# A change to a kernel

A Trainium2 kernel in raw Bass. Each change is traced through the code before it is run; then its result is given, and at the end why.

## The inputs

From the reference program:

~~~python
D_MODEL = 1024
BATCH = 1
SEQ = 256
DEPTH = 2
HEAD_DIM = 64
ROPE_DIM = HEAD_DIM // 4
ROPE_THETA = 500000.0
NORM_EPS = 1e-6
Q_BLOCK = 128
SCALE = HEAD_DIM ** -0.5
NEG = -1e30
FORCE = 1e9
NSA_HEADS = 5
CMP_BLOCK = 32
CMP_STRIDE = 16
CMP_HIDDEN = 128
SLC_BLOCK = 64
SLC_TOPN = 16
WIN = 512
DSA_HEADS = 5
IDX_HEADS = 8
IDX_DIM = 32
IDX_ROPE_DIM = IDX_DIM // 4
DSA_TOPK_MAX = 256
DIL_PAIRS = ((128, 1), (512, 4), (2048, 16))
DIL_HEADS_PER_GROUP = 2
DIL_HEADS = len(DIL_PAIRS) * DIL_HEADS_PER_GROUP
DIL_KEYS = DIL_PAIRS[0][0] // DIL_PAIRS[0][1] + 1
D_MIX = (NSA_HEADS + DSA_HEADS + DIL_HEADS) * HEAD_DIM
D_FF = 2816
CONV_WIDTH = 3
IN_SPLITS = (
    NSA_HEADS * HEAD_DIM,
    HEAD_DIM, HEAD_DIM,
    HEAD_DIM, HEAD_DIM,
    HEAD_DIM, HEAD_DIM,
    3 * NSA_HEADS,
    DSA_HEADS * HEAD_DIM, HEAD_DIM, HEAD_DIM,
    IDX_HEADS * IDX_DIM, IDX_DIM, IDX_HEADS,
    DIL_HEADS * HEAD_DIM, DIL_HEADS * HEAD_DIM, DIL_HEADS * HEAD_DIM,
)
DEPTH_2 = 1
def setup_inputs(seed=0):
    out = dict(first_inputs(seed))
    for name, value in second_inputs(seed + 1).items():
        if name != "x":
            out[name + "_2"] = value
    return out
def setup_inputs(seed=0):
    import zlib
    import numpy as np
    out = dict(_drawn_inputs(seed))
    spreads = {}
    factors = {'cmp_pos': 4.847,
     'conv_b': 3.905,
     'lru_b_a_2': 64.0,
     'lru_b_x_2': 52.181,
     'hgrn_norm_2': 3.982,
     'lru_conv_b_2': 4.097}
    for name, (base, spread) in spreads.items():
        noise = np.random.default_rng([zlib.crc32(name.encode()), seed]).standard_normal(out[name].shape)
        drawn = base * np.exp(spread * noise) if base else spread * noise
        out[name] = jnp.asarray(drawn.astype(out[name].dtype))
    for name, factor in factors.items():
        out[name] = (out[name] * factor).astype(out[name].dtype)
    return out
~~~

## The kernel

This version passes the check below. Parts that the changes do not touch are left out, as marked.

~~~python
from contextlib import ExitStack
from itertools import zip_longest
import numpy as np
import concourse.bass as bass
from concourse import mybir
F32 = mybir.dt.float32
F32R = mybir.dt.float32r
BF16 = mybir.dt.bfloat16
ALU = mybir.AluOpType
ACT = mybir.ActivationFunctionType
AX = mybir.AxisListType
D = 1024
L = 256
# ... lines 14 to 16 left out
CH = 2048
RAW = 4
SPL = 3
AHEAD = SPL - 1
PIECE = 256
PCOLS = 2624
# ... lines 23 to 79 left out
        self.owner, self.sem, self.n, self.at = owner, sem, 0, {}
# ... lines 81 to 95 left out
    def wait_ge(self, sem, value):
        if self.seen.get(sem.name, 0) < value:
            self.e.wait_ge(sem, value)
            self.seen[sem.name] = value
# ... lines 100 to 104 left out
def program(nc, wst, prm, msk, prm2, gains, lvl, x, out):
    ctx = ExitStack()
    with ctx:
        def sb(name, shape, dt=F32):
            return ctx.enter_context(nc.sbuf_tensor(name, shape, dt))
        def sem(name):
            return ctx.enter_context(nc.semaphore(name))
        plan = stream_plan()
        tile_at = {entry[1:5]: m for m, entry in enumerate(plan)}
# ... lines 114 to 116 left out
        raw = sb("raw", [128, RAW, CH])
        whi = sb("whi", [128, SPL, CH], F32R)
        wlo = sb("wlo", [128, SPL, CH], F32R)
        X = sb("X", [128, 2, D])
        XN = sb("XN", [128, 2, D])
        hb2 = sb("hb2", [128, 8, 2, L], F32R)
        hh, hl = hb2[:, :, 0, :], hb2[:, :, 1, :]
        prmt = sb("prmt", [128, NPRM])
        mskt = sb("mskt", [128, 9, 128], BF16)
        PQ = sb("PQ", [128, 2 * PCOLS + 22 * L])
        P = PQ[:, 0:2 * PCOLS].rearrange("p (t c) -> p t c", t=2)
        QT = PQ[:, 2 * PCOLS:].rearrange("p (j q) -> p j q", q=L)
        gb = sb("gb", [128, D])
        rl = sb("rl", [128, 2, 512])
        E = sb("E", [128, 4, 512])
        PT = sb("PT", [128, 2, 512])
# ... lines 133 to 136 left out
        gh = sb("gh", [128, 2, 2, L], F32R)
        gl = sb("gl", [128, 2, 2, L], F32R)
# ... lines 139 to 142 left out
        PB = [ctx.enter_context(nc.psum_tensor(f"pb{i}", [128, 512], F32)) for i in range(8)]
        def par(name):
            a, w = at[name]
            return prmt[:, a:a + w]
# ... lines 147 to 149 left out
        ident = par("ident")
# ... lines 151 to 167 left out
        def halves(bank):
            return PB[bank][:, :].rearrange("p (f q) -> p f q", f=2)
        half = take(8)
        nscr = [take(8), take(8)]
        norm_of = {n: nscr[i % 2] for i, n in enumerate(
            [("n1", 0), ("n2", 0), ("n1", 1), ("n2", 1), "final", "mp", "post1", "lp", "post2"])}
# ... lines 174 to 206 left out
        XN2 = [XN[:, i // 2, 512 * (i % 2):512 * (i % 2) + 512].rearrange("p (f q) -> p f q", f=2) for i in range(4)]
        xc, T_r, T_i, aa = XN2
# ... lines 209 to 214 stand in the diff
            return (mg[:, 0, :, :], mg[:, 1, :, :]) if b else (gh[:, 0, :, :], gl[:, 0, :, :])
# ... lines 216 to 219 left out
        TQ, SQ, VQ, GQ, DQ = (Queue() for _ in range(5))
# ... lines 221 to 229 stand in the diff
                "ff_low ff_cc ff_tanh gh_done gated")
        (lo_v, x_new, mean_sq, hl_done, proj1, roped, qk_v, zeroed, pos_done, scored, cmp_v, maxed, normed, selected,
# ... lines 232 to 241 stand in the diff
        order = [m for m in range(NT) if not is_raw(m)]
        nth = {m: n for n, m in enumerate(order)}
        def landed(m):
            return s_raw[m % RAW], 16 * (m // RAW + 1)
# ... lines 246 to 260 left out
        def parts(m):
            return whi[:, split_slot(m), :], wlo[:, split_slot(m), :]
# ... lines 263 to 269 left out
        def full(slot, c, scale=1.0):
# ... lines 271 to 297 left out
        LAST = len(pairs) - 1
# ... lines 299 to 321 left out
        def columns(j):
# ... lines 323 to 328 stand in the diff
            x1, x2 = view[:, :, :, 0:r2], view[:, :, :, r2:2 * r2]
# ... lines 330 to 339 left out
        def tensor_program(e):
            q = TQ
            free = [None] * 8
            def bank_free(b):
                if free[b] is not None:
                    q.wait_ge(*free[b])
            def weights_ready(m):
                q.wait_ge(*hi[m])
                q.wait_ge(*lo_of(m)[m])
            def keep_warm(n):
                q.wait_ge(*dve["warm"])
                bank_free(3)
# ... lines 352 to 357 stand in the diff
                q.wait_ge(s_prm, 16)
                for t in range(2):
                    q.wait_ge(*diag[n, t])
                    for b in range(4):
                        bank_free(b)
                        for i in range(2):
                            mm = e.matmul(PB[b][:, i * L + t * 128:i * L + t * 128 + 128],
                                          X[:, t, (2 * b + i) * 128:(2 * b + i) * 128 + 128], dg[:, t, :],
                                          start=True, stop=True)
                        mm.then_inc(*turned(n, t, b))
                for b in range(4):
                    free[b] = hl_done[n, b]
            def tokens_half(m, t, bank, k0, first, last, ready, source=lambda k: (hh[:, k, :], hl[:, k, :])):
                wh, wl = (w.rearrange("p (k c) -> p k c", k=4) for w in parts(m))
                s, o = slice(t * 128, t * 128 + 128), PB[bank][:, :]
                weights_ready(m)
                if first:
                    bank_free(bank)
                for k in range(4):
                    high, low = source(k0 + k)
                    q.wait_ge(*ready[(k0 + k) // 2])
                    e.matmul(o, high[:, s], wh[:, k, :], start=first and k == 0, stop=False)
                    e.matmul(o, high[:, s], wl[:, k, :], start=False, stop=False)
                    mm = e.matmul(o, low[:, s], wh[:, k, :], start=False, stop=last and k == 3)
                mm.then_inc(*(used(m) if t else half_used(m)))
# ... lines 383 to 416 stand in the diff
                q.wait_ge(*gl_done[m])
# ... lines 418 to 420 left out
                for t in range(2):
                    s = slice(128 * t, 128 * t + 128)
                    for k in range(2):
                        ah, al = gh[:, j % 2, k, s], gl[:, j % 2, k, s]
                        for n in range(2):
                            o = PB[DOWNB[t, n]][:, :]
                            c = slice(512 * n, 512 * n + 512)
                            e.matmul(o, ah, wh[:, k, c], start=j == 0 and k == 0, stop=False)
# ... lines 429 to 437 stand in the diff
                        free[banks[0]], free[banks[1]] = proj(l, b, 0), proj(l, b, 1)
# ... lines 439 to 464 left out
                def compress():
# ... lines 466 to 468 left out
                    for c in range(2):
                        m = tile_at[l, "c", c, 0]
                        w = raw[:, m % RAW, :].rearrange("p (j h) -> p j h", j=16)
                        q.wait_ge(*landed(m))
                        for j in range(16):
                            r = 32 * (j % 4)
# ... lines 475 to 481 stand in the diff
                q.wait_ge(*roped[l, "ik"])
# ... lines 483 to 492 left out
                evicted(1)
# ... lines 494 to 513 stand in the diff
                def part(b, k, t):
                    tokens_half(tile_at[l, "in", b, k], t, 6 + t, 4 * k, k == 0, k == 1, n1)
# ... lines 516 to 560 left out
                def turned(p):
                    for j in halves_of(p):
                        b, n = 2 + j % 2, len(segments(j)) * (jobs[j][1] + 1) * 128
                        q.wait_ge(*normed[l, j])
                        bank_free(b)
                        for c in range(0, n, 128):
                            mm = e.transpose(PB[b][:, c:c + 128], weights_at(j)[:, c:c + 128], ident)
                        mm.then_inc(*mm_pt(l, j))
                        free[b] = pt_done(j)[l, j]
# ... lines 570 to 646 left out
                def out_half(n, k, t):
                    tokens_half(tile_at[l, "out", n, k], t, OUTB[t, n], 4 * k, k == 0, k == 1, mix)
# ... lines 649 to 700 left out
                q.wait_ge(*dve[l, "last values"])
                values(7, 7)
                turned(9)
# ... lines 704 to 712 stand in the diff
                mp = [hl_done["mp", b] for b in range(4)]
                def proj(j, bank, drained):
                    by_features(tile_at[2, "in", j, 0], bank, mp)
                    free[bank] = drained
# ... lines 717 to 831 left out
                    wide(tile_at[2, "up", j, 0], (b, b + 1), lp)
                    free[b], free[b + 1] = ff_sum[2, j, 0], ff_sum[2, j, 1]
                    if j:
                        down(tile_at[2, "down", j - 1, 0], j - 1, False)
                down(tile_at[2, "down", 15, 0], 15, True)
# ... lines 837 to 839 left out
        def scalar_program(e):
            q = SQ
            def split(m):
                if m is None:
                    return
                w = plan[m][5]
                q.wait_ge(*landed(m))
                if slot_before(m) is not None:
                    q.wait_ge(*used[slot_before(m)])
                e.activation(whi[:, split_slot(m), 0:w], raw[:, m % RAW, 0:w], ACT.Copy).then_inc(*hi(m))
            def ahead(*tile):
                split(two_on(*tile))
            def square(n, ready):
                ss = norm_of[n][:, 0:4]
                for t in range(2):
                    for c in range(2):
                        q.wait_ge(*ready(t, c))
# ... lines 857 to 863 stand in the diff
                q.wait_ge(s_prm, 16)
# ... lines 865 to 872 stand in the diff
                        k = 2 * b + i
                        a = e.activation(hh[:, k, :], PB[b][:, i * L:i * L + L], ACT.Copy, scale=gain[:, k:k + 1])
                    a.then_inc(*hh_done(n, b))
            def layer(l):
# ... lines 877 to 883 stand in the diff
                    for i, (c, w, scale, copies) in enumerate(turn_pairs[n]):
                        for slot, r0, r1, rows in copies:
                            a = e.activation(QT[r1:r1 + rows, slot, :], PB[b][r0:r0 + rows, i * L:i * L + L], ACT.Copy,
                                             scale=scale)
                    a.then_inc(*qk_a(l, n))
                def indexer(t):
                    n = 128 * (t + 1)
                    q.wait_ge(*mm_idx[l, t])
                    for h in range(4):
                        if h >= 2:
                            q.wait_ge(*scored[l, t, h - 2])
                        elif t == 0:
# ... lines 896 to 905 stand in the diff
                for t in range(2):
                    q.wait_ge(*proj(l, 0, t))
                e.activation(gs, P[:, :, C_G:C_G + 15], ACT.Exp, scale=-1.0).then_inc(*gate_exp(l))
# ... lines 909 to 917 left out
                ahead(l, "in", 4, 1)
# ... lines 919 to 925 stand in the diff
                    q.wait_ge(*q.prev)
                    e.activation(lam6[1], lam6[0], ACT.Exp, scale=-1.0).then_inc(*act("lam"))
                for j in range(11):
                    ahead(l, "up", j, 0)
# ... lines 930 to 938 stand in the diff
                        q.wait_ge(*ff_glu[l, j - 1])
                    for i in range(2):
                        q.wait_ge(*(used if i else half_used)[tile_at[l, "up", 11 + j, 0]])
                        e.activation(uu[:, i, :], PB[2 + i][:, L:2 * L], ACT.Copy).then_inc(*ff_low(l, j, 2 + i))
                    q.wait_ge(*ff_conv[l, j])
                    e.activation(th[:, :, :], cc[:, :, :], ACT.Tanh, scale=0.5).then_inc(*ff_tanh(l, j))
                    q.wait_ge(*ff_glu[l, j])
                    if j >= 2:
                        q.wait_ge(*used[tile_at[l, "down", j - 2, 0]])
# ... lines 948 to 954 stand in the diff
                        k, t, hs = jobs[j]
# ... lines 956 to 959 left out
                        if k == DI and t == 0:
                            c = segment(k, hs[0], t)[0]
                            e.activation(weights_at(j)[:, 0:3 * n], PB[b][:, 0:3 * n], ACT.Exp, bias=nm[:, c:c + 1],
                                         accum_out=den[:, c:c + 1]).then_inc(*exped(l, j))
# ... lines 964 to 968 left out
                def turned(p):
                    for j in halves_of(p):
                        n = len(segments(j)) * (jobs[j][1] + 1) * 128
                        if pt_done(j) is pt_v:
                            continue
                        q.wait_ge(*mm_pt[l, j])
                        if p >= 2:
                            q.wait_ge(*mm_val[l, p - 2])
                        e.activation(turned_at(j)[:, 0:n], PB[2 + j % 2][:, 0:n], ACT.Copy).then_inc(*pt_a(l, j))
# ... lines 978 to 1029 left out
                turned(8)
                ahead(l, "out", 1, 0)
# ... lines 1032 to 1039 stand in the diff
                    for c in range(2):
                        q.wait_ge(*done(t, c))
                        e.activation(E[:, 2 * t + c, :], PB[DOWNB[t, c]][:, :], ACT.Square, scale=1.0 / 32,
                                     accum_out=ss[:, 2 * t + c:2 * t + c + 1]).then_inc(*squares(n, t, c))
# ... lines 1044 to 1047 left out
            def second_block():
# ... lines 1049 to 1148 left out
                for n, k in enumerate(BRANCHES):
                    for half in range(2):
# ... lines 1151 to 1166 left out
                        for e2 in (2 * half, 2 * half + 1) if n == 3 else ():
# ... lines 1168 to 1170 left out
                            e.activation(merged_at(e2)[0], M[:, 2 * e2:2 * e2 + 2, :], ACT.Copy,
                                         scale=0.5).then_inc(*hh_done("merged", e2))
# ... lines 1173 to 1182 left out
                        q.wait_ge(*used[tile_at[2, "down", j - 2, 0]])
                    e.activation(gh[:, j % 2, :, :], z, ACT.Copy).then_inc(*gh_done(tile_at[2, "down", j, 0]))
# ... lines 1185 to 1191 left out
        def vector_program(e):
            q = VQ
            def split(m):
                if m is None or on_pool(m):
                    return
                w = plan[m][5]
                q.wait_ge(*hi[m])
                if slot_before(m) is not None:
                    q.wait_ge(*used[slot_before(m)])
                e.tensor_tensor(wlo[:, split_slot(m), 0:w], raw[:, m % RAW, 0:w], whi[:, split_slot(m), 0:w].bitcast(F32),
                                ALU.subtract).then_inc(*lo_v(m))
            def ahead(*tile):
                split(two_on(*tile))
            def mean(n, t):
# ... lines 1206 to 1217 stand in the diff
                        k = 2 * b + i
                        v = e.scalar_tensor_tensor(hl[:, k, :], PB[b][:, i * L:i * L + L], gain[:, k:k + 1],
                                                   hh[:, k, :].bitcast(F32), ALU.mult, ALU.subtract)
                    v.then_inc(*hl_done(n, b))
            def summed(l, j, i, dst):
                if i >= 2:
# ... lines 1224 to 1238 stand in the diff
                q.wait_ge(*act["lam"])
                e.tensor_scalar(z2, z, 2.0, None, ALU.add).then_inc(*dve())
# ... lines 1241 to 1262 left out
                e.tensor_scalar(hb[:, 2:4], par("lbx"), 0.5, None, ALU.mult).then_inc(*dve("half biases"))
            def layer(l):
# ... lines 1265 to 1271 stand in the diff
                    for i, (c, w, scale, copies) in enumerate(turn_pairs[n]):
# ... lines 1273 to 1302 left out
                def select():
                    for t in range(2):
# ... lines 1305 to 1309 left out
                        if t:
# ... lines 1311 to 1319 stand in the diff
                q.wait_ge(*proj(l, 0, 0))
                q.wait_ge(*proj(l, 0, 1))
                q.wait_ge(s_prm, 16)
# ... lines 1323 to 1412 left out
                highest, divided, shares, turned, mixed = attention(l)
# ... lines 1414 to 1442 left out
                turned(5)
# ... lines 1444 to 1451 stand in the diff
                shares()
# ... lines 1453 to 1455 left out
                turned(8)
# ... lines 1457 to 1473 stand in the diff
                        ap, c = ua[:, i, :], cc[:, i, :]
# ... lines 1475 to 1486 left out
                    m = tile_at[l, "down", j, 0]
                    q.wait_ge(*gh_done[m])
                    e.tensor_tensor(gl[:, j % 2, :, :], th[:, :, :], gh[:, j % 2, :, :].bitcast(F32),
                                    ALU.subtract).then_inc(*gl_done(m))
                    if j:
# ... lines 1492 to 1500 stand in the diff
                        k, t, hs = jobs[j]
                        b, n, ns = j % 2, 128 * (t + 1), len(segments(j))
                        q.wait_ge(*mm_score[l, j])
                        if k == DI and t == 0:
                            c = columns(j)[0]
                            e.tensor_reduce(nm[:, c:c + 1], PB[b][:, 0:3 * n], AX.X, ALU.max, negate=True).then_inc(*maxed(l, j))
# ... lines 1507 to 1557 left out
                def turned(p):
                    for j in halves_of(p):
                        n = len(segments(j)) * (jobs[j][1] + 1) * 128
                        if pt_done(j) is pt_v:
                            q.wait_ge(*mm_pt[l, j])
                            q.wait_ge(*mm_val[l, p - 2])
                            e.tensor_copy(turned_at(j)[:, 0:n], PB[2 + j % 2][:, 0:n]).then_inc(*pt_v(l, j))
# ... lines 1565 to 1818 left out
                    m = tile_at[2, "down", j, 0]
# ... lines 1820 to 1835 left out
        def pool_program(e):
            q = GQ
            def split(m):
                if not on_pool(m):
                    return
                w = plan[m][5]
                q.wait_ge(*hi[m])
                if slot_before(m) is not None:
                    q.wait_ge(*used[slot_before(m)])
                for c in range(0, w, PIECE):
                    s = slice(c, c + PIECE)
                    g = e.tensor_tensor(wlo[:, split_slot(m), s], raw[:, m % RAW, s], whi[:, split_slot(m), s].bitcast(F32),
                                        ALU.subtract)
                g.then_inc(*lo_g(m))
# ... lines 1850 to 1855 left out
            def ahead_to(n0, *tile):
                n1 = min(nth[tile_at[tile]] + AHEAD, len(order) - 1)
# ... lines 1858 to 1861 left out
            for l in range(2):
# ... lines 1863 to 1866 left out
                q.wait_ge(s_prm, 16)
                rope(e, q, rt_g, pool, roped_g(l, "qb"), C_QB + 64, 8, 64, 8, "cosh", "sinh")
                m = ahead_to(m, l, "in", 3, 1)
                for t in range(2):
# ... lines 1871 to 1876 stand in the diff
            root("mp")
# ... lines 1878 to 1881 left out
            g.then_inc(*zero_g("scan"))
            m = ahead_to(m, 2, "gate", BRANCHES[2], 1)
            q.wait_ge(*mean_sq["scan"])
            e.tensor_tensor(r8, ss8, half, ALU.pow).then_inc(*powed("scan"))
# ... lines 1886 to 1888 left out
            m = ahead_to(m, 2, "down", 15, 0)
# ... lines 1890 to 1898 stand in the diff
                    if is_raw(m - RAW):
                        q.wait_ge(*mm_cmp[m - RAW])
                    else:
                        q.wait_ge(*hi[m - RAW])
# ... lines 1903 to 1914 stand in the diff
                    e.dma_start(lv[:, :, :], lvl).then_inc(s_lvl, 16)
                if m == outer:
                    q.wait_ge(*b_used["merged", 3])
                    e.dma_start(gb[:, :], gains[1]).then_inc(s_gb, 16)
                if m == ffn:
                    q.wait_ge(*x_new["post1", 1, 1])
# ... lines 1921 to 2075 left out
~~~

## The check

Each version is built for the chip and then run in the instruction-level simulator with its race detector on. The run must end, and the outputs must be finite and agree with the reference within bounds. A version can fail by a data race, a semaphore race, a deadlock, NaN or inf, wrong values, a read of memory that it has not written, or a refusal by the build. The simulator fills memory that was never written with NaN and refuses most reads of bytes that still belong to an earlier tile.

## Change 1, to the kernel above

~~~diff
--- before.py
+++ after.py
@@ -209,6 +209,8 @@
         xp, s2, s4 = (M[:, 2 * i:2 * i + 2, :] for i in range(3))
         pr, cv = M[:, 6:8, :], lf
         ua, uu = (E[:, i, :].rearrange("p (f q) -> p f q", f=2) for i in range(2))
+        spread_r = rl[:, 1, 0:L]
+        ones = PT[:, 1, 0:128]
         def merged_at(b):
             if b >= 2:
                 return hh[:, 2 * b:2 * b + 2, :], hl[:, 2 * b:2 * b + 2, :]
@@ -221,9 +223,9 @@
         def signals(owner, names):
             return [Signal(owner, sem(n)) for n in names.split()]
         (warm_mm, half_used, used, turned, mm_qk, mm_idx, mm_cmp, mm_kv, mm_cs, mm_score, mm_pt, mm_val, mm_last, mm_ce,
-         mm_small, mm_level) = pe_all = signals(
+         mm_small, mm_level, spread) = pe_all = signals(
             TQ, "warm_mm half_used used turned mm_qk mm_idx mm_cmp mm_kv mm_cs mm_score mm_pt mm_val mm_last mm_ce "
-                "mm_small mm_level")
+                "mm_small mm_level spread")
         (hi, squares, diag, hh_done, proj0, qk_a, gate_exp, relu, tanh_h, exped, pt_a, last_v, ce_turned, mix_hh, act,
          ff_low, ff_cc, ff_tanh, gh_done, gated) = act_all = signals(
             SQ, "hi squares diag hh_done proj0 qk_a gate_exp relu tanh_h exped pt_a last_v ce_turned mix_hh act "
@@ -232,10 +234,10 @@
          mix_hl, pt_v, dve, ff_sum, ff_conv, ff_glu, gl_done, level_w, picked, b_used) = dve_all = signals(
             VQ, "lo_v x_new mean_sq hl_done proj1 roped qk_v zeroed pos_done scored cmp_v maxed normed selected "
                 "mix_hl pt_v dve ff_sum ff_conv ff_glu gl_done level_w picked b_used")
-        lo_g, powed, zero_g, roped_g, pool = pool_all = signals(GQ, "lo_g powed zero_g roped_g pool")
+        lo_g, powed, zero_g, roped_g, ones_set, pool = pool_all = signals(GQ, "lo_g powed zero_g roped_g ones_set pool")
         every = [*pe_all, *act_all, *dve_all, *pool_all]
         s_raw = [sem(f"s_raw{i}") for i in range(RAW)]
-        s_xt = [sem("s_x0"), sem("s_x1")]
+        s_xh = [sem("s_x0"), sem("s_x1")]
         s_prm, s_msk, s_out, s_prm2, s_lvl, s_gb = (sem(n) for n in ("s_prm", "s_msk", "s_out", "s_prm2", "s_lvl", "s_gb"))
         def is_raw(m):
             return plan[m][0] == "raw"
@@ -323,6 +325,15 @@
             return [segment(q, h, jobs[j][1])[0] for q, h in segments(j)]
         OUTB = {(0, 0): 4, (1, 0): 5, (0, 1): 0, (1, 1): 1}
         DOWNB = {(t, n): 4 + 2 * t + n for t in range(2) for n in range(2)}
+        TURNB = {"n1": ((2, 3), (4, 5)), "n2": ((2, 3), (6, 7))}
+        def stream_ready(n, t, h):
+            name, l = n
+            if name == "n2":
+                return x_new[("out", l), t, h]
+            return x_new[("down", l - 1), t, h] if l else (s_xh[h], 32)
+        def last_down(l, t, n):
+            m = tile_at[l, "down", 10, 0]
+            return used[m] if t and n else half_used[m, t, n]
         def rope(e, q, room, step, done, c0, nh, hd, r2, cos, sin):
             n = 2 * nh * r2
             view = P[:, :, c0:c0 + nh * hd].rearrange("p t (h d) -> p t h d", d=hd)
@@ -352,6 +363,20 @@
                 for i in range(n):
                     mm = e.matmul(PB[3][:, :], PT[:, 1, 0:128], PT[:, 1, :], start=True, stop=True)
                 mm.then_inc(*warm_mm())
+            def turn_half(n, h, *ts):
+                q.wait_ge(s_prm, 16)
+                for t in ts:
+                    q.wait_ge(*stream_ready(n, t, h))
+                    for i in range(4):
+                        b = TURNB[n[0]][h][i // 2]
+                        if t == 0 and i % 2 == 0:
+                            bank_free(b)
+                        k = 4 * h + i
+                        mm = e.transpose(PB[b][:, i % 2 * L + t * 128:i % 2 * L + t * 128 + 128],
+                                         X[:, t, k * 128:k * 128 + 128], ident)
+                        if t and i % 2:
+                            mm.then_inc(*turned(n, 2 * h + i // 2))
+                            free[b] = hl_done[n, 2 * h + i // 2]
             def turn(n, warm):
                 keep_warm(warm)
                 dg = PT[:, 0, 0:256].rearrange("p (t c) -> p t c", t=2)
@@ -383,34 +408,43 @@
             def by_tokens(m, banks, k0, first, last, ready, **source):
                 for t in range(2):
                     tokens_half(m, t, banks[t], k0, first, last, ready, **source)
+            def features(m, bank, j, k0, k1, ready):
+                wh, wl = (w.rearrange("p (k c) -> p k c", k=8) for w in parts(m))
+                if k0 == 0 and j == 0:
+                    weights_ready(m)
+                    bank_free(bank)
+                o = PB[bank][:, j * L:j * L + L]
+                s = slice(j * 128, j * 128 + 128)
+                for k in range(k0, k1):
+                    q.wait_ge(*ready[k // 2])
+                    e.matmul(o, wh[:, k, s], hh[:, k, :], start=k == 0, stop=False)
+                    e.matmul(o, wh[:, k, s], hl[:, k, :], start=False, stop=False)
+                    mm = e.matmul(o, wl[:, k, s], hh[:, k, :], start=False, stop=k == 7)
+                if k1 == 8:
+                    mm.then_inc(*(used(m) if j else half_used(m)))
             def by_features(m, bank, ready):
+                for j in range(2):
+                    features(m, bank, j, 0, 8, ready)
+            def wide_features(m, bank, j, k0, k1, ready):
                 wh, wl = (w.rearrange("p (k c) -> p k c", k=8) for w in parts(m))
-                weights_ready(m)
-                bank_free(bank)
-                for j in range(2):
-                    o = PB[bank][:, j * L:j * L + L]
-                    s = slice(j * 128, j * 128 + 128)
-                    for k in range(8):
-                        q.wait_ge(*ready[k // 2])
-                        e.matmul(o, wh[:, k, s], hh[:, k, :], start=k == 0, stop=False)
-                        e.matmul(o, wh[:, k, s], hl[:, k, :], start=False, stop=False)
-                        mm = e.matmul(o, wl[:, k, s], hh[:, k, :], start=False, stop=k == 7)
-                    mm.then_inc(*(used(m) if j else half_used(m)))
-            def wide(m, banks, ready):
-                wh, wl = (w.rearrange("p (k c) -> p k c", k=8) for w in parts(m))
-                weights_ready(m)
-                for j in range(2):
-                    s = slice(j * 128, j * 128 + 128)
-                    both, high = PB[banks[j]][:, :], PB[banks[j]][:, 0:L]
-                    bank_free(banks[j])
-                    for k in range(7):
-                        q.wait_ge(*ready[k // 2])
-                        e.matmul(both, wh[:, k, s], hb2[:, k, :, :].rearrange("p i q -> p (i q)"), start=k == 0, stop=False)
-                        e.matmul(high, wl[:, k, s], hh[:, k, :], start=False, stop=False)
+                if k0 == 0:
+                    if j == 0:
+                        weights_ready(m)
+                    bank_free(bank)
+                s = slice(j * 128, j * 128 + 128)
+                both, high = PB[bank][:, :], PB[bank][:, 0:L]
+                for k in range(k0, min(k1, 7)):
+                    q.wait_ge(*ready[k // 2])
+                    e.matmul(both, wh[:, k, s], hb2[:, k, :, :].rearrange("p i q -> p (i q)"), start=k == 0, stop=False)
+                    e.matmul(high, wl[:, k, s], hh[:, k, :], start=False, stop=False)
+                if k1 == 8:
                     q.wait_ge(*ready[3])
                     e.matmul(high, wl[:, 7, s], hh[:, 7, :], start=False, stop=False)
                     mm = e.matmul(both, wh[:, 7, s], hb2[:, 7, :, :].rearrange("p i q -> p (i q)"), start=False, stop=True)
                     mm.then_inc(*(used(m) if j else half_used(m)))
+            def wide(m, banks, ready):
+                for j in range(2):
+                    wide_features(m, banks[j], j, 0, 8, ready)
             def down(m, j, last):
                 wh, wl = (w.rearrange("p (k c) -> p k c", k=2) for w in parts(m))
                 weights_ready(m)
@@ -429,9 +463,31 @@
                             e.matmul(o, ah, wl[:, k, c], start=False, stop=False)
                             mm = e.matmul(o, al, wh[:, k, c], start=False, stop=last and k == 1)
                     mm.then_inc(*(used(m) if t else half_used(m)))
+            def down_quarter(l, t, n):
+                m = tile_at[l, "down", 10, 0]
+                wh, wl = (w.rearrange("p (k c) -> p k c", k=2) for w in parts(m))
+                weights_ready(m)
+                q.wait_ge(*gl_done[m])
+                s, c, o = slice(128 * t, 128 * t + 128), slice(512 * n, 512 * n + 512), PB[DOWNB[t, n]][:, :]
+                for k in range(2):
+                    e.matmul(o, gh[:, 0, k, s], wh[:, k, c], start=False, stop=False)
+                    e.matmul(o, gh[:, 0, k, s], wl[:, k, c], start=False, stop=False)
+                    mm = e.matmul(o, gl[:, 0, k, s], wh[:, k, c], start=False, stop=k == 1)
+                mm.then_inc(*(used(m) if t and n else half_used(m, t, n)))
+                free[DOWNB[t, n]] = x_new[("down", l), t, n]
+            def spread_scales(l):
+                q.wait_ge(*ones_set[l])
+                bank_free(1)
+                for t in range(2):
+                    q.wait_ge(*diag[("n2", l), t])
+                    mm = e.matmul(PB[1][:, 128 * t:128 * t + 128], ones, PT[:, 0, 128 * t:128 * t + 128], start=True, stop=True)
+                mm.then_inc(*spread(l))
+                free[1] = dve[l, "spread"]
             def layer(l):
                 n1 = [hl_done[("n1", l), b] for b in range(4)]
-                turn(("n1", l), 3 if l else 4)
+                if l == 0:
+                    keep_warm(10)
+                    turn_half(("n1", 0), 0, 0, 1)
                 def project(b, k, banks):
                     by_tokens(tile_at[l, "in", b, k], banks, 4 * k, k == 0, k == 1, n1)
                     if k:
@@ -475,7 +531,10 @@
                             mm = e.matmul(PB[4][r:r + 32, 128 * c:128 * c + 128], PT[:, c, 16 * j:16 * j + 32], w[:, j, :],
                                           start=j < 4, stop=j >= 12)
                         mm.then_inc(*mm_cmp(m))
-                project(0, 0, (0, 1))
+                first = tile_at[l, "in", 0, 0]
+                tokens_half(first, 0, 0, 0, True, False, n1)
+                turn_half(("n1", l), 1, 0, 1)
+                tokens_half(first, 1, 1, 0, True, False, n1)
                 project(0, 1, (0, 1))
                 project(1, 0, (2, 3))
                 evicted(0)
@@ -494,20 +553,31 @@
                 q.wait_ge(*roped[l, "qa"])
                 transposed(6, 8)
                 attention(l, transposed, evicted)
-                free[4], free[5], free[6], free[7] = (mix_hl[l, b] for b in range(4))
-                for b, bank in OUTB.items():
-                    free[bank] = x_new[("out", l), b[0], b[1]]
-                turn(("n2", l), 3)
                 n2 = [hl_done[("n2", l), b] for b in range(4)]
-                for j in range(11):
-                    wide(tile_at[l, "up", j, 0], (0, 1), n2)
+                a0, u0 = tile_at[l, "up", 0, 0], tile_at[l, "up", 11, 0]
+                features(a0, 0, 0, 0, 4, n2)
+                turn_half(("n2", l), 1, 1)
+                features(a0, 0, 1, 0, 4, n2)
+                for i in range(2):
+                    wide_features(u0, 2 + i, i, 0, 4, n2)
+                for i in range(2):
+                    features(a0, 0, i, 4, 8, n2)
+                for i in range(2):
+                    wide_features(u0, 2 + i, i, 4, 8, n2)
+                free[0], free[2], free[3] = ff_sum[l, 0, 0], ff_sum[l, 0, 2], ff_sum[l, 0, 3]
+                spread_scales(l)
+                for j in range(1, 11):
+                    by_features(tile_at[l, "up", j, 0], j % 2, n2)
+                    free[j % 2] = ff_sum[l, j, 0]
                     wide(tile_at[l, "up", 11 + j, 0], (2, 3), n2)
-                    free[0], free[1], free[2], free[3] = (ff_sum[l, j, i] for i in range(4))
-                    if j:
-                        down(tile_at[l, "down", j - 1, 0], j - 1, False)
-                down(tile_at[l, "down", 10, 0], 10, True)
-                for (t, n), b in DOWNB.items():
-                    free[b] = x_new[("down", l), t, n]
+                    free[2], free[3] = ff_sum[l, j, 2], ff_sum[l, j, 3]
+                    down(tile_at[l, "down", j - 1, 0], j - 1, False)
+                down_quarter(l, 0, 0)
+                down_quarter(l, 1, 0)
+                down_quarter(l, 0, 1)
+                if l == 0:
+                    turn_half(("n1", 1), 0, 0, 1)
+                down_quarter(l, 1, 1)
             def attention(l, transposed, evicted):
                 n1 = [hl_done[("n1", l), b] for b in range(4)]
                 mix = [mix_hl[l, b] for b in range(4)]
@@ -704,9 +774,15 @@
                 values(8)
                 values(9)
                 out_half(1, 0, 1)
-                for n in range(2):
-                    for t in range(2):
-                        out_half(n, 1, t)
+                free[4], free[5], free[6], free[7] = (mix_hl[l, b] for b in range(4))
+                out_half(0, 1, 0)
+                out_half(0, 1, 1)
+                out_half(1, 1, 0)
+                turn_half(("n2", l), 0, 0, 1)
+                out_half(1, 1, 1)
+                for b, bank in OUTB.items():
+                    free[bank] = x_new[("out", l), b[0], b[1]]
+                turn_half(("n2", l), 1, 0)
             def second_block():
                 q.wait_ge(s_prm2, 16)
                 turn("mp", 8)
@@ -857,7 +933,22 @@
                         s = e.activation(E[:, 2 * t + c, :], X[:, t, 512 * c:512 * c + 512], ACT.Square, scale=1.0 / 32,
                                          accum_out=ss[:, 2 * t + c:2 * t + c + 1])
                     s.then_inc(*squares(n, t))
-            def norm(n, ready, gain, first=False):
+            def square_half(n, h):
+                ss = norm_of[n][:, 0:4]
+                for t in range(2):
+                    q.wait_ge(*stream_ready(n, t, h))
+                    e.activation(XN[:, t, 512 * h:512 * h + 512], X[:, t, 512 * h:512 * h + 512], ACT.Square,
+                                 scale=1.0 / 32, accum_out=ss[:, 2 * t + h:2 * t + h + 1]).then_inc(*squares(n, t, h))
+            def high_half(n, h, gain):
+                q.wait_ge(s_prm, 16)
+                for b in (2 * h, 2 * h + 1):
+                    q.wait_ge(*turned[n, b])
+                    for i in range(2):
+                        k = 2 * b + i
+                        a = e.activation(hh[:, k, :], PB[TURNB[n[0]][h][b % 2]][:, i * L:i * L + L], ACT.Copy,
+                                         scale=gain[:, k:k + 1])
+                    a.then_inc(*hh_done(n, b))
+            def norm(n, ready, gain):
                 square(n, ready)
                 r = norm_of[n][:, 6:8]
                 dg = PT[:, 0, 0:256].rearrange("p (t c) -> p t c", t=2)
@@ -865,8 +956,6 @@
                 for t in range(2):
                     q.wait_ge(*powed[n, t])
                     e.activation(dg[:, t, :], ident, ACT.Copy, scale=r[:, t:t + 1]).then_inc(*diag(n, t))
-                if first:
-                    split(0)
                 for b in range(4):
                     q.wait_ge(*turned[n, 1, b])
                     for i in range(2):
@@ -877,7 +966,9 @@
                 def project(b, t, bank):
                     c0, w = BLOCKS[b]
                     q.wait_ge(*(used if t else half_used)[tile_at[l, "in", b, 1]])
-                    e.activation(P[:, t, c0:c0 + w], PB[bank][:, 0:w], ACT.Copy).then_inc(*proj0(l, b, t))
+                    q.wait_ge(*powed[("n1", l), t])
+                    e.activation(P[:, t, c0:c0 + w], PB[bank][:, 0:w], ACT.Copy,
+                                 scale=norm_of["n1", l][:, 6 + t:7 + t]).then_inc(*proj0(l, b, t))
                 def transposed(n):
                     b = PAIRB[n]
                     q.wait_ge(*mm_qk[l, n])
@@ -896,10 +987,19 @@
                             q.wait_ge(*scored[l, 1, h + 2])
                         e.activation(rl[:, h % 2, 0:2 * n], PB[4 + h][:, 0:2 * n], ACT.Relu,
                                      scale=0.0625).then_inc(*relu(l, t, h))
-                norm(("n1", l), (lambda t, n: (s_xt[t], 16)) if l == 0 else (lambda t, n: x_new[("down", l - 1), t, n]),
-                     par(f"n1{l}"), first=l == 0)
                 if l == 0:
+                    q.wait_ge(*landed(0))
+                    for c in range(0, CH, 1024):
+                        e.activation(whi[:, 0, c:c + 1024], raw[:, 0, c:c + 1024],
+                                     ACT.Copy).then_inc(*(hi(0) if c else hi("first")))
+                    high_half(("n1", 0), 0, par("n10"))
                     split(1)
+                else:
+                    ahead(0, "down", 10, 0)
+                    square_half(("n1", 1), 0)
+                    high_half(("n1", 1), 0, par("n11"))
+                    square_half(("n1", 1), 1)
+                high_half(("n1", l), 1, par(f"n1{l}"))
                 ahead(l, "in", 0, 0)
                 ahead(l, "in", 0, 1)
                 project(0, 0, 0)
@@ -919,7 +1019,17 @@
                 project(4, 0, 0)
                 transposed(7)
                 attention(l, transposed, project)
-                norm(("n2", l), lambda t, n: x_new[("out", l), t, n], par(f"n2{l}"))
+                ahead(l, "out", 0, 1)
+                ahead(l, "out", 1, 1)
+                n2 = ("n2", l)
+                square_half(n2, 0)
+                high_half(n2, 0, par(f"n2{l}"))
+                square_half(n2, 1)
+                high_half(n2, 1, par(f"n2{l}"))
+                for t in range(2):
+                    q.wait_ge(*powed[n2, t])
+                    e.activation(PT[:, 0, 128 * t:128 * t + 128], ident, ACT.Copy,
+                                 scale=norm_of[n2][:, 6 + t:7 + t]).then_inc(*diag(n2, t))
                 cw, cbp = par(f"cw{l}"), par(f"cb{l}")
                 if l == 0:
                     e.activation(lam6[0], par("lam"), ACT.Abs).then_inc(*act())
@@ -930,9 +1040,9 @@
                     ahead(l, "up", 11 + j, 0)
                     if j:
                         q.wait_ge(*gl_done[tile_at[l, "down", j - 1, 0]])
+                    q.wait_ge(*ff_sum[l, j, 0])
                     for i in range(2):
                         f = 2 * j + i
-                        q.wait_ge(*ff_sum[l, j, i])
                         e.activation(cc[:, i, :], ua[:, i, :], ACT.Identity, scale=cw[:, 3 * f + 2:3 * f + 3],
                                      bias=cbp[:, f:f + 1]).then_inc(*ff_cc(l, j, i))
                     if j:
@@ -948,7 +1058,8 @@
                     e.activation(gh[:, j % 2, :, :], th[:, :, :], ACT.Copy).then_inc(*gh_done(tile_at[l, "down", j, 0]))
                     if j:
                         ahead(l, "down", j - 1, 0)
-                ahead(l, "down", 10, 0)
+                if l:
+                    ahead(l, "down", 10, 0)
             def attention(l, transposed, project):
                 def weights(p):
                     for j in halves_of(p):
@@ -1032,8 +1143,6 @@
                 turned(9)
                 mixed(2)
                 mixed(3)
-                ahead(l, "out", 0, 1)
-                ahead(l, "out", 1, 1)
             def post_norm(n, done):
                 ss = norm_of[n][:, 0:4]
                 for t in range(2):
@@ -1206,12 +1315,23 @@
                 z = norm_of[n]
                 e.scalar_tensor_tensor(z[:, 4 + t:5 + t], z[:, 2 * t:2 * t + 1], 1e-6, z[:, 2 * t + 1:2 * t + 2], ALU.add,
                                        ALU.add).then_inc(*mean_sq(n, t))
-            def norm(n, gain, first=False):
+            def means(n):
+                for t in range(2):
+                    for h in range(2):
+                        q.wait_ge(*squares[n, t, h])
+                    mean(n, t)
+            def low_half(n, h, gain):
+                for b in (2 * h, 2 * h + 1):
+                    q.wait_ge(*hh_done[n, b])
+                    for i in range(2):
+                        k = 2 * b + i
+                        v = e.scalar_tensor_tensor(hl[:, k, :], PB[TURNB[n[0]][h][b % 2]][:, i * L:i * L + L],
+                                                   gain[:, k:k + 1], hh[:, k, :].bitcast(F32), ALU.mult, ALU.subtract)
+                    v.then_inc(*hl_done(n, b))
+            def norm(n, gain):
                 for t in range(2):
                     q.wait_ge(*squares[n, t])
                     mean(n, t)
-                if first:
-                    split(0)
                 for b in range(4):
                     q.wait_ge(*hh_done[n, b])
                     for i in range(2):
@@ -1224,15 +1344,19 @@
                     q.wait_ge(*ff_low[l, j, i])
                     e.tensor_tensor(dst, PB[i][:, 0:L], dst, ALU.add).then_inc(*ff_sum(l, j, i))
                     return
-                m, b = tile_at[l, "up", j, 0], i if l < 2 else 2 * (j % 2) + i
-                q.wait_ge(*(used if i else half_used)[m])
-                e.tensor_reduce(dst, PB[b][:, :].rearrange("p (h q) -> p q h", h=2), AX.X, ALU.add).then_inc(*ff_sum(l, j, i))
-            def add_rows(n, m, bank_of):
-                for t in range(2):
-                    for c in range(2):
-                        xs = X[:, t, 512 * c:512 * c + 512]
-                        q.wait_ge(*m(t, c))
-                        e.tensor_tensor(xs, xs, PB[bank_of[t, c]][:, :], ALU.add).then_inc(*x_new(n, t, c))
+                q.wait_ge(*(used if i else half_used)[tile_at[l, "up", j, 0]])
+                e.tensor_reduce(dst, PB[2 * (j % 2) + i][:, :].rearrange("p (h q) -> p q h", h=2), AX.X,
+                                ALU.add).then_inc(*ff_sum(l, j, i))
+            def add_out(l, t, n):
+                m, xs = tile_at[l, "out", n, 1], X[:, t, 512 * n:512 * n + 512]
+                q.wait_ge(*(used if t else half_used)[m])
+                e.tensor_tensor(xs, xs, PB[OUTB[t, n]][:, :], ALU.add).then_inc(*x_new(("out", l), t, n))
+            def add_down(l, t, n):
+                xs = X[:, t, 512 * n:512 * n + 512]
+                q.wait_ge(*last_down(l, t, n))
+                q.wait_ge(*powed[("n2", l), t])
+                e.scalar_tensor_tensor(xs, PB[DOWNB[t, n]][:, :], norm_of["n2", l][:, 6 + t:7 + t], xs, ALU.mult,
+                                       ALU.add).then_inc(*x_new(("down", l), t, n))
             def decay():
                 lam = par("lam")
                 ab, z, z2, p, sp = lam6
@@ -1265,7 +1389,9 @@
                 def project(b, bank):
                     c0, w = BLOCKS[b]
                     q.wait_ge(*used[tile_at[l, "in", b, 1]])
-                    e.tensor_copy(P[:, 1, c0:c0 + w], PB[bank][:, 0:w]).then_inc(*proj1(l, b))
+                    q.wait_ge(*powed[("n1", l), 1])
+                    e.tensor_scalar(P[:, 1, c0:c0 + w], PB[bank][:, 0:w], norm_of["n1", l][:, 7:8], None,
+                                    ALU.mult).then_inc(*proj1(l, b))
                 def transposed(n):
                     b = PAIRB[n]
                     q.wait_ge(*mm_qk[l, n])
@@ -1311,9 +1437,35 @@
                             e.tensor_copy(selm[:, 1, 0:128], sc[:, 1, 0:128])
                         v = e.tensor_tensor(selm[:, t, dg], sc[:, t, dg], causal, ALU.min)
                     v.then_inc(*selected(l))
-                norm(("n1", l), par(f"n1{l}"), first=l == 0)
+                n1 = ("n1", l)
                 if l == 0:
+                    q.wait_ge(*landed(0))
+                    for c in range(0, CH, 1024):
+                        q.wait_ge(*(hi[0] if c else hi["first"]))
+                        s = slice(c, c + 1024)
+                        v = e.tensor_tensor(wlo[:, 0, s], raw[:, 0, s], whi[:, 0, s].bitcast(F32), ALU.subtract)
+                    v.then_inc(*lo_v(0))
+                    q.wait_ge(s_prm, 16)
+                    low_half(n1, 0, par("n10"))
+                    for h in range(2):
+                        q.wait_ge(s_xh[h], 32)
+                        for t in range(2):
+                            xs = X[:, t, 512 * h:512 * h + 512]
+                            e.scalar_tensor_tensor(XN[:, t, 512 * h:512 * h + 512], xs, 1.0 / D, xs, ALU.mult, ALU.mult,
+                                                   accum_out=norm_of[n1][:, 2 * t + h:2 * t + h + 1]).then_inc(*squares(t, h))
+                    for t in range(2):
+                        q.wait_ge(*squares[t, 1])
+                        mean(n1, t)
                     split(1)
+                else:
+                    add_down(0, 0, 0)
+                    add_down(0, 1, 0)
+                    add_down(0, 0, 1)
+                    low_half(n1, 0, par("n11"))
+                    add_down(0, 1, 1)
+                    ahead(0, "down", 10, 0)
+                    means(n1)
+                low_half(n1, 1, par(f"n1{l}"))
                 ahead(l, "in", 0, 0)
                 ahead(l, "in", 0, 1)
                 project(0, 1)
@@ -1444,8 +1596,10 @@
                 highest(7)
                 c0, w = BLOCKS[5]
                 q.wait_ge(*mm_last[l])
-                e.tensor_copy(P[:, :, c0:c0 + w], PB[7][:, 256:384].rearrange("p (t c) -> p t c",
-                                                                            t=2)).then_inc(*dve(l, "last values"))
+                for t in range(2):
+                    v = e.tensor_scalar(P[:, t, c0:c0 + w], PB[7][:, 256 + 64 * t:320 + 64 * t],
+                                        norm_of[n1][:, 6 + t:7 + t], None, ALU.mult)
+                v.then_inc(*dve(l, "last values"))
                 mixed(0)
                 mixed(1)
                 highest(8)
@@ -1457,17 +1611,27 @@
                 turned(9)
                 mixed(2)
                 mixed(3)
+                n2 = ("n2", l)
                 ahead(l, "out", 0, 1)
+                add_out(l, 0, 0)
+                add_out(l, 1, 0)
+                add_out(l, 0, 1)
+                low_half(n2, 0, par(f"n2{l}"))
+                add_out(l, 1, 1)
                 ahead(l, "out", 1, 1)
-                add_rows(("out", l), lambda t, n: (used if t else half_used)[tile_at[l, "out", n, 1]], OUTB)
-                norm(("n2", l), par(f"n2{l}"))
+                means(n2)
+                low_half(n2, 1, par(f"n2{l}"))
+                q.wait_ge(*spread[l])
+                e.tensor_copy(spread_r, PB[1][:, 0:L]).then_inc(*dve(l, "spread"))
                 cw = par(f"cw{l}")
                 for j in range(11):
                     ahead(l, "up", j, 0)
                     if j:
                         q.wait_ge(*ff_cc[l, j - 1, 1])
-                    for i in range(2):
-                        summed(l, j, i, ua[:, i, :])
+                    q.wait_ge(*used[tile_at[l, "up", j, 0]])
+                    q.wait_ge(*dve[l, "spread"])
+                    e.tensor_tensor(ua, halves(j % 2), spread_r.unsqueeze(1).broadcast_to([128, 2, L]),
+                                    ALU.mult).then_inc(*ff_sum(l, j, 0))
                     ahead(l, "up", 11 + j, 0)
                     for i in range(2):
                         f = 2 * j + i
@@ -1492,9 +1656,11 @@
                         ahead(l, "down", j - 1, 0)
                     if l == 0 and j == 4:
                         decay()
-                ahead(l, "down", 10, 0)
-                m = tile_at[l, "down", 10, 0]
-                add_rows(("down", l), lambda t, n: (used if t else half_used)[m], DOWNB)
+                if l:
+                    for n in range(2):
+                        for t in range(2):
+                            add_down(1, t, n)
+                    ahead(1, "down", 10, 0)
             def attention(l):
                 def highest(p):
                     for j in halves_of(p):
@@ -1871,6 +2037,8 @@
                     q.wait_ge(*proj(l, 3, t))
                 rope(e, q, rt_g, pool, roped_g(l, "qc"), C_QC + 256, 8, 64, 8, "cosh", "sinh")
                 m = ahead_to(m, l, "out", 1, 1)
+                q.wait_ge(*mm_val[l, LAST])
+                e.memset(ones, 1.0).then_inc(*ones_set(l))
                 root(("n2", l))
                 m = ahead_to(m, l, "down", 10, 0)
             root("final")
@@ -1890,9 +2058,10 @@
             root("post2")
         def sync_program(e):
             q = DQ
-            for t in range(2):
-                e.dma_start(X[:, t, :], x[0, 128 * t:128 * t + 128, :]).then_inc(s_xt[t], 16)
-            e.dma_start(prmt[:, :], prm).then_inc(s_prm, 16)
+            def load_x(h):
+                for t in range(2):
+                    c = slice(512 * h, 512 * h + 512)
+                    e.dma_start(X[:, t, c], x[0, 128 * t:128 * t + 128, c]).then_inc(s_xh[h], 16)
             def load(m):
                 w = plan[m][5]
                 if m >= RAW:
@@ -1903,12 +2072,17 @@
                         q.wait_ge(*lo_of(m - RAW)[m - RAW])
                 e.dma_start(raw[:, m % RAW, 0:w], wst[m, :, 0:w]).then_inc(s_raw[m % RAW], 16)
             load(0)
-            e.dma_start(mskt[:, :, :], msk).then_inc(s_msk, 16)
-            e.dma_start(gb[:, :], gains[0]).then_inc(s_gb, 16)
+            e.dma_start(prmt[:, :], prm).then_inc(s_prm, 16)
+            load_x(0)
+            load_x(1)
             second = tiles_before(tile_at[2, "in", 4, 0])
             outer = tiles_before(tile_at[2, "out", 0, 0])
             ffn = tiles_before(tile_at[2, "up", 0, 0])
             for m in range(1, NT):
+                if m == RAW:
+                    e.dma_start(mskt[:, :, :], msk).then_inc(s_msk, 16)
+                if m == tile_at[0, "up", 0, 0]:
+                    e.dma_start(gb[:, :], gains[0]).then_inc(s_gb, 16)
                 if m == second:
                     q.wait_ge(*x_new[("down", 1), 1, 1])
                     e.dma_start(PQ[:, 0:NPRM2], prm2).then_inc(s_prm2, 16)
~~~

### Trace

1. The diff in order.
- Names: `spread_r = rl[:, 1, 0:L]`, `ones = PT[:, 1, 0:128]`; signals `spread` (PE) and `ones_set` (Pool); `s_xt` becomes `s_xh`, indexed by column half.
- Tables: `TURNB` puts n1 in banks (2,3),(4,5) and n2 in (2,3),(6,7). `stream_ready` and `last_down` are new.
- PE: `turn_half` transposes unscaled X. `features` and `wide_features` cut the up projections by k range. `down_quarter`, `spread_scales` and a new order of out/turn/up are added.
- ACT: `square_half`, `high_half`, scale r at eviction of P, diag of n2 later, `ff_sum[l, j, 0]` for both halves of `ua`.
- DVE: `means`, `low_half`, `add_out`, `add_down`, squares of the first norm taken on DVE, r at eviction, `spread_r` multiplied into `ua`.
- Pool: `memset(ones)` after `mm_val[l, LAST]`. DMA: x in four pieces, prm/msk/gb moved.

2. Arithmetic of the deferred scale. Before, the diagonal carried r into hh/hl. Now hh/hl hold gain times X, and P is multiplied by `norm_of["n1", l][:, 6 + t:7 + t]`. Token t is the partition of P, so a per-partition scalar is right. The last-values block has tokens on partitions as well: columns 256+64t with scalar 6+t. For n2 the output is feature by token, so r must lie along the free axis. `e.matmul(PB[1][:, 128 * t:...], ones, PT[:, 0, ...])` gives sum over p of 1 * diag[p, q] = r[q] on each partition. `ua` is scaled by it. The linear factor `uu` stays unscaled, and `add_down` scales the down result by r per token. The product needs one r on each factor and gets both.

3. Is the first load safe? `s_xh[h]` receives two DMAs of 16, and every reader waits for 32, the full sum of both. No reader uses an intermediate value. `raw[:, 0]` is guarded by `landed(0)`. The first split increments `hi("first")` for columns 0 to 1023 and `hi(0)` for 1024 to 2047; DVE waits for each before reading its part. This closes.

4. `ones` overlaps the attention operand PT[:, 1]. Pool waits on `mm_val[l, LAST]`; PE matmuls complete in program order, so earlier value matmuls have read it. PE waits for `ones_set[l]` before reading. PT[:, 0] is written by ACT after `high_half` has waited on `turned[n, 3]`, a PE increment after `values(9)`. `spread_scales` then waits on both diags. Closed.

5. Bank 1 in `spread_scales`: `free[1]` is `x_new[("out", l), 1, 1]`, from `OUTB[1, 1] = 1`, so the residual add has read the bank. Then `free[1] = dve[l, "spread"]` holds `by_features` for j=1 until the copy is made. Bank 0 at a0 waits for `x_new[("out", l), 0, 1]`. Closed. The two transposes per bank in `turn_half` do not accumulate, so the clearing of bits between them costs nothing.

6. The first norm's squares on DVE end in `.then_inc(*squares(t, h))`, followed by `q.wait_ge(*squares[t, 1])`. The signal `squares` is listed under `SQ`, and ACT increments it for later norms. Can the wait be met? If its numbering counts ACT's later increments first, the recorded value cannot be reached at layer 0. If DVE's four come first, they are values 1 to 4, and the wait works. ACT's first later increment waits on `x_new[("out", 0), ...]`, which follows them. The body of `Signal` and the order in which programs are numbered are left out, so this stays a possible hang, not a shown one.

7. Now the up projection at its start, l=0. The calls run:
`features(a0, 0, 0, 0, 4, n2)`, `features(a0, 0, 1, 0, 4, n2)`, then `for i in range(2): features(a0, 0, i, 4, 8, n2)`.
All four name bank 0. Output columns are `j * L:j * L + L`: 0 to 255 for j=0, 256 to 511 for j=1. In fp32 the two halves are 1 KiB each, together exactly one 2 KiB bank. M is 128, so all four quadrants are written.

8. By hand:
- Call 1, j=0: k=0 has `start=k == 0` true, clears the bank's bits, then sets columns 0 to 255. k=1..3 accumulate. No stop yet.
- `turn_half(("n2", l), 1, 1)` writes banks 6 and 7 only.
- Call 2, j=1: k=0 again has start true. The Trainium skill's PSUM page says that `first_mm` clears the written-bits of the whole 2 KiB bank in the quadrants written, not just the addressed columns. Bits of columns 0 to 255 are now clear; their data remain. Columns 256 to 511 get set.
- Call 3, j=0, k=4: start is false. Bits on columns 0 to 255 are clear, so the first matmul overwrites. The sum over k=0..3 is lost. Later matmuls add to the new value.
- Call 4, j=1, k=4: its bits are still set, so it accumulates all eight blocks correctly.

9. Does anything restore the lost half? Between calls 2 and 3 only `wide_features` runs, on banks 2 and 3. `if k0 == 0 and j == 0` guards only the waits, not the start flag. DVE reads `halves(j % 2)` for j=0, bank 0, after `used[a0]`. Feature half 0 of up block 0 therefore holds the contraction over k=4..7 alone, 512 of 1024 inputs.

10. Is the same true of `wide_features`? There i=0 goes to bank 2 and i=1 to bank 3, each with its own first flag, and `high` lies inside the same bank after `both` has started it. No second start reaches either bank, so this closes. `by_features` for j=1 to 10 finishes j=0 over k=0..7 before j=1 starts; clearing bits of a finished group does not change data. Closed too.

11. `down_quarter`: banks 4 to 7 were started at down block 0 and stay open; all four quarters use start=False and stop at k=1. Order is (0,0), (1,0), (0,1), then the n1 transposes for l=0 into banks 2 and 3, then (1,1). Banks 2 and 3 wait for `ff_sum[0, 10, 2]` and `ff_sum[0, 10, 3]`. Later n1 half 1 uses banks 4 and 5, whose `free` is the x_new of (0,0) and (0,1). Closed.

12. Size of the error: 128 of the 2816 gate features lose half their contraction, in both layers. They pass the convolution, with taps along tokens, then tanh and the product with `uu`, then the down matrix into every column of X. The values stay finite, since the overwriting matmul writes real data. Such an error is far beyond rounding of split fp32 products.

13. Weighing: the interleaved groups in bank 0 give a wrong result on a chip on every schedule, with all waits satisfied. The shared `squares` signal could hang the kernel earlier, but only under a numbering the printed lines do not show. The forecast is a run that ends with finite outputs that disagree with the reference, from the second start in bank 0.

Verdict before the run: it gives wrong values (chance of passing: 8 in 100).

### Result

The version deadlocked.

~~~text
DeadlockException: Deadlock detected!
simulate(): machine quiescent with 15 timeline(s) still parked — deadlock:
  Core 0: DVE waits for ACT, ACT waits for PE, PE waits for DVE.
  Core 0: DVE is stuck at I-8343 (TensorScalarPtr, kernel.py:1316): squares (Sem118) is 4 and must be >= 29. ACT I-7207 (Activation, kernel.py:940) would add 1, but comes 123 instructions after I-7009, where ACT is stuck; 25 more instructions would add 
~~~

## Trying a fix

Step 6 names it: DVE needs `squares` >= 29 and finds its own 4. The 29 is `squares[0, 1]`, DVE's third, so ACT's 26 are likely counted first. DVE needs its own signal. Step 8's second start in bank 0 is mended too. The message is cut.

~~~diff
--- before.py
+++ after.py
@@ -558,9 +558,8 @@
                 features(a0, 0, 0, 0, 4, n2)
                 turn_half(("n2", l), 1, 1)
-                features(a0, 0, 1, 0, 4, n2)
                 for i in range(2):
                     wide_features(u0, 2 + i, i, 0, 4, n2)
-                for i in range(2):
-                    features(a0, 0, i, 4, 8, n2)
+                features(a0, 0, 0, 4, 8, n2)
+                features(a0, 0, 1, 0, 8, n2)
                 for i in range(2):
                     wide_features(u0, 2 + i, i, 4, 8, n2)
@@ -1453,7 +1452,7 @@
                             xs = X[:, t, 512 * h:512 * h + 512]
                             e.scalar_tensor_tensor(XN[:, t, 512 * h:512 * h + 512], xs, 1.0 / D, xs, ALU.mult, ALU.mult,
-                                                   accum_out=norm_of[n1][:, 2 * t + h:2 * t + h + 1]).then_inc(*squares(t, h))
+                                                   accum_out=norm_of[n1][:, 2 * t + h:2 * t + h + 1]).then_inc(*dve("squares", t, h))
                     for t in range(2):
-                        q.wait_ge(*squares[t, 1])
+                        q.wait_ge(*dve["squares", t, 1])
                         mean(n1, t)
                     split(1)
~~~

The four squares now count on `dve`, whose increments all come from DVE, so both waits can be met and `squares` belongs to ACT alone. In bank 0, feature half 0 ends its eight blocks before half 1 starts, so no open sum loses its bits. The early split of `a0` and `u0` otherwise stays. The risk is a fault further on, which the early deadlock hid, in left-out lines on banks or buffers. Chance of passing: 77 in 100.

The patched version passed the check.

The run confirms that the wait can now be met and that the kernel ends with values within bounds; the patched version was not run on a chip. It cures the fault, since the data wait stays, on a counter that DVE alone raises. The bank 0 hunk, which no run tested alone, gives up the early start of feature half 1. Mending the flag in `features` to `start=k == 0 and j == 0` would by the PSUM rule keep that start on a chip; this was not run.

## Why change 1 failed

A wait for a count can be met only if enough increments can come before it. Where each increment is 1, as here, it also protects the data only if each increment that it does not count is ordered after the wait, or after the increments that it counts. Increments made by the compute instructions of one engine alone give this simply. Two engines may share a signal if every wait's number keeps to it. In this code a `Signal` has one owner, one counter `n` and one table `at`. Before the change only ACT incremented `squares` in the printed lines. The message gives 29 for DVE's third increment, so 26 increments were numbered ahead of DVE's four. Only DVE's four can come before the wait. The wait value is in the instruction stream, so a chip would hang too.

For bank 0 the rule is that a start clears the bits of every open sum in that bank, in the quadrants that it writes. The old `by_features` finished j=0 before j=1 started.

The trace in hindsight. Step 6 found the right place and the right mechanism, then left it as "a possible hang, not a shown one", and step 13 ranked it below bank 0. Step 13's forecast of a run that ends with finite outputs, and the verdict of wrong values, were false. Step 5 also miscounts: `turn_half` makes four transposes per bank, two feature blocks for each of two `t`, though its conclusion holds. The printed code leaned one way. `squares` stands in `act_all` with owner `SQ`, and `scalar_program` comes before `vector_program`, both in the definitions and in the signal lists. Waits look up entries of later programs, such as `hl_done` in the PE program, so values are likely fixed by a count over whole programs rather than by run-time order. The wait could be met only with DVE numbered ahead of ACT, which nothing printed suggests.

Steps 7 to 9 remain sound by the PSUM page. That fault lies behind the deadlock, and its effect alone was not run. The patched version does not have it, since j=0 is finished before j=1 starts.

To carry over. When a change moves an increment to another engine but keeps a signal whose wait values are numbered per program, compute the value under the build's numbering and compare it with the increments that can occur before the wait. If that comparison gives a hang at the kernel's start, it decides the result before any wrong value later can.
